# Flat slot schedule for the attention and projection work interleaved with the expert loop, and a finer split of the stick-breaking softmax on the Vector engine

A Trainium2 kernel in raw Bass, reviewed for correctness before it was run.

## The reference

~~~python
import jax, jax.numpy as jnp
from jax import lax
import numpy as np
D_MODEL = 1024
BATCH = 1
SEQ = 256
DEPTH = 2
N_META = 16
N_A_LAYERS = DEPTH // 2
N_B_LAYERS = DEPTH - N_A_LAYERS
N_HEADS = 8
HEAD_DIM = D_MODEL // N_HEADS
N_KV_HEADS = 2
GROUP = N_HEADS // N_KV_HEADS
ROPE_THETA = 500000.0
IDX_HEADS = 4
IDX_DIM = 64
INDEX_TOPK = 256
Q_BLOCK = 128
PEER_HEADS = 8
PEER_QUERY_DIM = 256
PEER_HALF = PEER_QUERY_DIM // 2
N_KEYS = 128
N_EXPERTS = N_KEYS * N_KEYS
PEER_TOPK = 16
PEER_CHUNK = 128
RMS_EPS = 1e-6
A_Q = N_HEADS * HEAD_DIM
A_K = N_KV_HEADS * HEAD_DIM
A_V = N_KV_HEADS * HEAD_DIM
A_QI = IDX_HEADS * IDX_DIM
A_KI = IDX_DIM
A_WI = IDX_HEADS
A_COLS = A_Q + A_K + A_V + A_QI + A_KI + A_WI
A_SPLITS = [A_Q, A_Q + A_K, A_Q + A_K + A_V, A_Q + A_K + A_V + A_QI, A_Q + A_K + A_V + A_QI + A_KI]
kernel_name = "yoco_dsa_stickbreak_peer_meta"
def rms_norm(x, gain):
    xf = x.astype(jnp.float32)
    y = xf * lax.rsqrt(jnp.mean(xf * xf, axis=-1, keepdims=True) + RMS_EPS)
    return (y * gain.astype(jnp.float32)).astype(x.dtype)
def partial_rope(x, pos):
    d = x.shape[-1]
    r = d // 4
    half = r // 2
    inv = ROPE_THETA ** (-jnp.arange(half, dtype=jnp.float32) * 2.0 / r)
    ang = pos[:, None] * inv[None, :]
    cos = jnp.cos(ang)[None, :, None, :]
    sin = jnp.sin(ang)[None, :, None, :]
    xf = x.astype(jnp.float32)
    x1 = xf[..., :half]
    x2 = xf[..., half:r]
    out = jnp.concatenate([x1 * cos - x2 * sin, x2 * cos + x1 * sin, xf[..., r:]], axis=-1)
    return out.astype(x.dtype)
def to_blocks(a):
    b, t = a.shape[:2]
    a = a.reshape((b, t // Q_BLOCK, Q_BLOCK) + a.shape[2:])
    return jnp.moveaxis(a, 1, 0)
def from_blocks(a):
    a = jnp.moveaxis(a, 0, 1)
    return a.reshape((a.shape[0], a.shape[1] * a.shape[2]) + a.shape[3:])
def dsa_attention(hn, w_in, q_gain, k_gain, w_o, pos, topk):
    b, t, _ = hn.shape
    proj = hn @ w_in
    q, k, v, qi, ki, wi = jnp.split(proj, A_SPLITS, axis=-1)
    q = partial_rope(rms_norm(q.reshape(b, t, N_HEADS, HEAD_DIM), q_gain), pos)
    k = partial_rope(rms_norm(k.reshape(b, t, N_KV_HEADS, HEAD_DIM), k_gain), pos)
    v = v.reshape(b, t, N_KV_HEADS, HEAD_DIM)
    qi = partial_rope(qi.reshape(b, t, IDX_HEADS, IDX_DIM), pos) * (IDX_DIM ** -0.5)
    ki = partial_rope(ki.reshape(b, t, 1, IDX_DIM), pos)[:, :, 0]
    wi = wi * (IDX_HEADS ** -0.5)
    key_pos = jnp.arange(t)
    gather = jax.vmap(lambda a, i: a[i])
    def block(args):
        qb, qib, wib, t0 = args
        qpos = t0 + jnp.arange(Q_BLOCK)
        causal = key_pos[None, :] <= qpos[:, None]
        score = jnp.einsum('bqhd,bsd->bqhs', qib.astype(jnp.float32), ki.astype(jnp.float32))
        score = jnp.einsum('bqhs,bqh->bqs', jax.nn.relu(score), wib.astype(jnp.float32))
        score = jnp.where(causal[None], score, -jnp.inf)
        _, sel = lax.top_k(score, topk)
        valid = sel <= qpos[None, :, None]
        k_sel = gather(k, sel)
        v_sel = gather(v, sel)
        qg = qb.reshape(b, Q_BLOCK, N_KV_HEADS, GROUP, HEAD_DIM)
        logits = jnp.einsum('bqhgd,bqnhd->bqhgn', qg, k_sel).astype(jnp.float32) * (HEAD_DIM ** -0.5)
        logits = jnp.where(valid[:, :, None, None, :], logits, -jnp.inf)
        p = jax.nn.softmax(logits, axis=-1).astype(v.dtype)
        o = jnp.einsum('bqhgn,bqnhd->bqhgd', p, v_sel)
        return o.reshape(b, Q_BLOCK, N_HEADS * HEAD_DIM)
    starts = jnp.arange(t // Q_BLOCK) * Q_BLOCK
    o = lax.map(block, (to_blocks(q), to_blocks(qi), to_blocks(wi), starts))
    return from_blocks(o) @ w_o
def stick_breaking_attention(hn, w_q, w_o, k, v):
    b, t, _ = hn.shape
    q = (hn @ w_q).reshape(b, t, N_KV_HEADS, GROUP, HEAD_DIM)
    key_pos = jnp.arange(t)
    def block(args):
        qb, t0 = args
        qpos = t0 + jnp.arange(Q_BLOCK)
        causal = key_pos[None, :] < qpos[:, None]
        z = jnp.einsum('bqhgd,bshd->bhgqs', qb, k).astype(jnp.float32) * (HEAD_DIM ** -0.5)
        log_keep = jnp.where(causal, jax.nn.log_sigmoid(-z), 0.0)
        between = lax.cumsum(log_keep, axis=4, reverse=True) - log_keep
        a = jnp.where(causal, jnp.exp(jax.nn.log_sigmoid(z) + between), 0.0).astype(v.dtype)
        o = jnp.einsum('bhgqs,bshd->bqhgd', a, v)
        return o.reshape(b, Q_BLOCK, N_HEADS * HEAD_DIM)
    starts = jnp.arange(t // Q_BLOCK) * Q_BLOCK
    o = lax.map(block, (to_blocks(q), starts))
    return from_blocks(o) @ w_o
def peer_ffn(hn, w_q, subkeys, u, v):
    b, t, d = hn.shape
    n = b * t
    xt = hn.reshape(n, d)
    q = (xt @ w_q).reshape(n, PEER_HEADS, 2, PEER_HALF)
    s = jnp.einsum('nhcd,ckd->nhck', q, subkeys).astype(jnp.float32)
    s_top, i_top = lax.top_k(s, PEER_TOPK)
    cand = s_top[:, :, 0, :, None] + s_top[:, :, 1, None, :]
    cand_id = i_top[:, :, 0, :, None] * N_KEYS + i_top[:, :, 1, None, :]
    best, pick = lax.top_k(cand.reshape(n, PEER_HEADS, PEER_TOPK * PEER_TOPK), PEER_TOPK)
    ids = jnp.take_along_axis(cand_id.reshape(n, PEER_HEADS, PEER_TOPK * PEER_TOPK), pick, axis=-1)
    g = jax.nn.softmax(best, axis=-1).astype(hn.dtype)
    n_chunks = n // PEER_CHUNK
    def chunk(args):
        xc, ic, gc = args
        u_sel = u[ic]
        v_sel = v[ic]
        act = jax.nn.gelu(jnp.einsum('cd,ced->ce', xc, u_sel), approximate=False) * gc
        return jnp.einsum('ce,ced->cd', act, v_sel)
    out = lax.map(chunk, (xt.reshape(n_chunks, PEER_CHUNK, d),
                          ids.reshape(n_chunks, PEER_CHUNK, PEER_HEADS * PEER_TOPK),
                          g.reshape(n_chunks, PEER_CHUNK, PEER_HEADS * PEER_TOPK)))
    return out.reshape(b, t, d)
def setup_inputs(seed: int = 0) -> dict:
    key = jax.random.key(seed)
    ks = jax.random.split(key, 20)
    f32 = jnp.float32
    hd = N_HEADS * HEAD_DIM
    def nrm(k, shape, scale):
        return jax.random.normal(k, shape, f32) * scale
    def gain(k, shape):
        return 1.0 + 0.02 * jax.random.normal(k, shape, f32)
    return {
        "x": nrm(ks[0], (BATCH, SEQ, D_MODEL), 1.0),
        "meta_tokens": nrm(ks[1], (N_META, D_MODEL), 1.0),
        "a_norm": gain(ks[2], (N_A_LAYERS, D_MODEL)),
        "a_w_in": nrm(ks[3], (N_A_LAYERS, D_MODEL, A_COLS), D_MODEL ** -0.5),
        "a_q_norm": gain(ks[4], (N_A_LAYERS, HEAD_DIM)),
        "a_k_norm": gain(ks[5], (N_A_LAYERS, HEAD_DIM)),
        "a_w_o": nrm(ks[6], (N_A_LAYERS, hd, D_MODEL), hd ** -0.5),
        "kv_norm": gain(ks[7], (D_MODEL,)),
        "kv_w": nrm(ks[8], (D_MODEL, 2 * N_KV_HEADS * HEAD_DIM), D_MODEL ** -0.5),
        "b_norm": gain(ks[9], (N_B_LAYERS, D_MODEL)),
        "b_w_q": nrm(ks[10], (N_B_LAYERS, D_MODEL, hd), D_MODEL ** -0.5),
        "b_w_o": nrm(ks[11], (N_B_LAYERS, hd, D_MODEL), hd ** -0.5),
        "ffn_norm": gain(ks[12], (DEPTH, D_MODEL)),
        "peer_w_q": nrm(ks[13], (DEPTH, D_MODEL, PEER_HEADS * PEER_QUERY_DIM), D_MODEL ** -0.5),
        "peer_subkeys": nrm(ks[14], (DEPTH, 2, N_KEYS, PEER_HALF), PEER_HALF ** -0.5),
        "peer_u": nrm(ks[15], (DEPTH, N_EXPERTS, D_MODEL), D_MODEL ** -0.5),
        "peer_v": nrm(ks[16], (DEPTH, N_EXPERTS, D_MODEL), 0.1),
    }
def reference(x, meta_tokens, a_norm, a_w_in, a_q_norm, a_k_norm, a_w_o, kv_norm, kv_w,
              b_norm, b_w_q, b_w_o, ffn_norm, peer_w_q, peer_subkeys, peer_u, peer_v):
    b, s, d = x.shape
    t = s + N_META
    t_pad = -(-t // Q_BLOCK) * Q_BLOCK
    h = jnp.concatenate([jnp.broadcast_to(meta_tokens[None].astype(x.dtype), (b, N_META, d)), x], axis=1)
    h = jnp.pad(h, ((0, 0), (0, t_pad - t), (0, 0)))
    pos = jnp.arange(t_pad, dtype=jnp.float32)
    topk = min(INDEX_TOPK, s // 4)
    shared_k = None
    shared_v = None
    for layer in range(DEPTH):
        if layer < N_A_LAYERS:
            h = h + dsa_attention(rms_norm(h, a_norm[layer]), a_w_in[layer], a_q_norm[layer],
                                  a_k_norm[layer], a_w_o[layer], pos, topk)
        else:
            j = layer - N_A_LAYERS
            h = h + stick_breaking_attention(rms_norm(h, b_norm[j]), b_w_q[j], b_w_o[j], shared_k, shared_v)
        h = h + peer_ffn(rms_norm(h, ffn_norm[layer]), peer_w_q[layer], peer_subkeys[layer],
                         peer_u[layer], peer_v[layer])
        if layer == N_A_LAYERS - 1:
            kv = (rms_norm(h, kv_norm) @ kv_w).reshape(b, t_pad, 2 * N_KV_HEADS, HEAD_DIM)
            shared_k, shared_v = jnp.split(kv, 2, axis=2)
    return h[:, N_META:N_META + s]
_drawn_inputs = setup_inputs
def setup_inputs(seed=0):
    import zlib
    import numpy as np
    out = dict(_drawn_inputs(seed))
    spreads = {}
    factors = {'a_q_norm': 8.0, 'a_k_norm': 8.0, 'kv_norm': 4.544, 'b_norm': 8.0, 'ffn_norm': 5.525}
    for name, (base, spread) in spreads.items():
        noise = np.random.default_rng([zlib.crc32(name.encode()), seed]).standard_normal(out[name].shape)
        drawn = base * np.exp(spread * noise) if base else spread * noise
        out[name] = __import__('jax').numpy.asarray(drawn.astype(out[name].dtype))
    for name, factor in factors.items():
        out[name] = (out[name] * factor).astype(out[name].dtype)
    return out
~~~

## The kernel before

This version passed the check below.

Parts that the change does not touch are left out, as marked.

~~~python
from contextlib import ExitStack
import concourse.bass as bass
from concourse import mybir
F32 = mybir.dt.float32
U32 = mybir.dt.uint32
ALU = mybir.AluOpType
ACT = mybir.ActivationFunctionType
AX = mybir.AxisListType
P = 128
D = 1024
KC = D // P
META = 16
TILES = 3
NT = [META, P, P]
OFF = [0, META, META + P]
T = META + 2 * P
KEYS = [META, META + P, T]
HEADS = 8
KV = 2
GROUP = HEADS // KV
IDX_HEADS = 4
TOPK = 64
Q_COLS = HEADS * 128
A_COLS = 1860
EXPERTS = 16384
NKEYS = 128
SEL = 16
GT = 16
SCALE = 128.0 ** -0.5
IDX_SCALE = 1.0 / 16.0
EPS = 1e-6
NEG = -1.0e30
MASKED = -3.0e38
TAKEN = -3.4e38
TAKEN_BELOW = -3.2e38
WB = 6
RING = 8
LAG = 11
XC = META + P
class Chain:
    def __init__(self, eng, sem):
        self.eng, self.sem, self.n = eng, sem, 0
    def mark(self, ins):
        self.n += 1
        ins.then_inc(self.sem, 1)
    def need(self):
        self.eng.wait_ge(self.sem, self.n)
    def do(self, ins):
        self.mark(ins)
        self.need()
def build(nc, x, meta, a_norm, a_w_in, a_q_norm, a_k_norm, a_w_o, kv_norm, kv_w, b_norm, b_w_q, b_w_o,
# ... lines 52 to 54 left out
    with ExitStack() as ctx:
        def sb(name, cols, dt=F32, rows=P):
            return ctx.enter_context(nc.sbuf_tensor(name, [rows, cols], dt))
        def sem(name):
            return ctx.enter_context(nc.semaphore(name))
        bank = ctx.enter_context(nc.psum_tensor("banks", [P, 8, 512], F32))
# ... lines 61 to 73 left out
        QT = qt_t[:, :].rearrange("p (s m n) -> p s m n", s=2, n=XC)
        qm_t = sb("meta_queries_T", 2 * P)
        QM = qm_t[:, :].rearrange("p (c m) -> p c m", c=2)
# ... lines 77 to 79 left out
        XR = xr_t[:, :].rearrange("p (i d) -> p i d", d=D)
        dg_t = sb("diagonals", 16 * P)
        DG = dg_t[:, :].rearrange("p (k m) -> p k m", m=P)
        l_t = sb("logits", GROUP * T)
        L = l_t[:, :].rearrange("p (h k) -> p h k", k=T)
# ... lines 85 to 87 left out
        SC, WK = e_t[:, 0:T], e_t[:, T:2 * T]
# ... lines 89 to 93 left out
        PT = pt_t[:, :].rearrange("p (j m) -> p j m", m=512)
        TMP = pt_t[:, 0:1280]
# ... lines 96 to 98 left out
        PJ = {(1, "all"): s_t[:, 0:1920], (0, "k"): xr_t[:, 0:1920], (0, "q"): xr_t[:, 0:Q_COLS],
              (2, "k"): re_t[:, 256:2176], (2, "q"): xr_t[:, 2 * D:2 * D + Q_COLS]}
        PJ = {k: a.rearrange("p (b d) -> p b d", d=P) for k, a in PJ.items()}
        XH = sb("x_norm", D)
        grow = sb("ffn_gain_row", D)
        V_t = sb("values", TILES * 256)
        V = V_t[:, :].rearrange("p (i d) -> p i d", d=256)
# ... lines 106 to 111 left out
        WI = WI_t[:, :].rearrange("p (i h) -> p i h", i=TILES)
        BIAS = sb("bias", T)
        BIAS0 = sb("bias_T0", META)
        LATER = sb("later", T + 1)
        rope_t = sb("rope", TILES * 48)
        RO = rope_t[:, :].rearrange("p (i c) -> p i c", c=48)
# ... lines 118 to 127 left out
        XS = sb("select_tokens", P)
        XSEL = sb("tokens_of_rows", META)
# ... lines 130 to 139 left out
        OH = sb("one_hot", 2 * 256)
        id_f = sb("id_f", 3 * SEL)
        IDS = [sb(f"ids{p}", SEL, U32) for p in range(4)]
        nb0 = sb("minus_best", 1)
        GE = sb("gate_exp", SEL)
        GS = sb("gate_sum", 2)
        GA = [sb(f"gates{p}", SEL) for p in range(4)]
        DOT = [sb(f"dots{p}", SEL) for p in range(2)]
        GL = sb("gelu", SEL)
        AV = [sb(f"activations{p}", SEL) for p in range(2)]
        SSQ = sb("sum_squares", 11)
        MS = sb("mean_squares", 11)
        RT = sb("roots", 11)
        RS = sb("rstd", 11)
# ... lines 154 to 218 left out
        NORM = {("a", 1): 0, ("a", 0): 1, ("a", 2): 2, ("f0", 1): 3, ("f0", 0): 4, ("f0", 2): 5,
                ("b", 0): 6, ("b", 1): 7, ("f1", 1): 8, ("b", 2): 9, ("f1", 2): 10}
        XTC = [2, 4, 6, 8, 10, 12, 14, 18, 20, 24, 26]
        GAIN = {"a": 0, "kv": 1, "b": 2, "f0": 3, "f1": 4}
        PARTS = {(1, "all"): 1, (0, "k"): 2, (2, "k"): 3, (2, "q"): 4, (0, "q"): 5}
        WITH_Q = {(1, "all"): 1, (2, "q"): 2, (0, "q"): 3}
        WITH_K = {(1, "all"): 1, (0, "k"): 2, (2, "k"): 3}
        ATT = {(0, 1): 0, (0, 0): 1, (0, 2): 2, (1, 1): 3, (1, 2): 4}
        STEPS = {(0, 1): 0, (0, 2): 24, (1, 1): 48, (1, 2): 84}
        STREAM = ([("a_wo", m) for m in range(8)] + [("pq0", m) for m in range(16)]) * 2 + \
                 ([("kv", m) for m in range(4)] + [("b_wq", m) for m in range(8)] +
                  [("b_wo", m) for m in range(8)] + [("pq1", m) for m in range(16)]) * 2
        EVENTS = {}
        for _l, _i in ((0, 1), (0, 2), (1, 1), (1, 2)):
            for _k, _m in ((("pq", 4),) if _l == 0 else (("kv", 2), ("bq", 2), ("pq", 4))):
                for _q in range(_m):
                    EVENTS[_l, _i, _k, _q] = len(EVENTS)
        SCORES = {}
        for _l, _i, _n in ((0, 1, 4), (0, 2, 4), (0, 0, 1), (1, 1, 4), (1, 2, 4)):
            for _q in range(_n):
                SCORES[_l, _i, _q] = len(SCORES)
        WO_CHUNK = {(0, 1): 0, (0, 2): 2, (1, 1): 4, (1, 2): 6}
        PBANK = {(1, "all"): 0, (0, "k"): 6, (2, "k"): 6, (0, "q"): 6, (2, "q"): 6}
        KBANK = [4, 2, 6]
        def turn_bank(l, i, g, j):
            return 2 * g + j if (l, i) == (0, 1) else (0, 4, 5)[j]
        def pv_bank(l, i, g):
            return 4 + g if (l, i) == (0, 1) else 3
        def logit_banks(l, i, g):
            n, keys = NT[i], KEYS[i]
            if (l, i) == (0, 1):
                return bank[:n, 2 * g:2 * g + 2, :].rearrange("p b (t k) -> p (b t) k", k=256)[:, :, :keys]
            return bank[:n, 0:4, :keys]
        def weights_at(l, i, g):
            return XH[:, :].rearrange("p (j m) -> p j m", m=512) if (l, i, g) == (0, 1, 1) else PT
        def logits_at(l, i, g):
            return R4 if (l, i, g) == (0, 1, 1) else L
        PTD = {(0, 1): 0, (0, 2): 2, (1, 1): 4, (1, 2): 6}
        FIN = {(0, 1): 1, (0, 0): 2, (0, 2): 3, (1, 1): 4, (1, 2): 5}
        HEAD_RANGE = {"all": (0, 10), "q": (0, 8), "k": (8, 10)}
        def first_block(l, i, kind):
            at = {"wo": 0, "pq": 8} if l == 0 else {"kv": 0, "bq": 4, "wo": 12, "pq": 20}
            return STEPS[l, i] + at[kind]
        GROUPS = ([(0, 1, j) for j in range(8)] + [(0, 0, 0)] + [(0, 2, j) for j in range(8)] +
                  [(1, 1, j) for j in range(8)] + [(1, 2, j) for j in range(8)])
        NG = len(GROUPS)
        ROUTE_STEPS = 9
        ROUTE_AT = {}
        for _m in range(1, NG):
            for _p in range(ROUTE_STEPS):
                _at = max(16 * (_m - 1) - 3, 0) + _p
                ROUTE_AT.setdefault(divmod(_at, 16), []).append((_m, _p))
        ENDS = {7: (0, 1), 8: (0, 0), 16: (0, 2), 24: (1, 1), 32: (1, 2)}
        def half_work(l, i, g, slots=(0, 0, 2, 4, 6, 7)):
            return [(k, name, l, i, g) for k, name in zip(slots, ("logits", "soft_a", "soft_b", "turn", "turned", "pv"))]
        def norm_work(k, kind, i):
            return [(k, "norm", kind, i), (k + 1, "xhT", kind, i), (k + 2, "xT", kind, i)]
        def blocks_work(name, what, blocks, slots):
            return [(k, name, *what, m) for m, k in zip(blocks, slots, strict=True)]
        def attention_b(i):
            wo = [("wo", (1, i)), ("pq", (1, i))]
            return {1: ((norm_work(2, "b", 0) if i == 1 else []) + norm_work(4 if i == 1 else 3, "b", i) +
                        blocks_work("kv", (i,), range(0, 4), (8, 10, 12, 14))),
                    2: blocks_work("bq", (i,), range(0, 8), (0, 1, 3, 5, 7, 10, 12, 14)),
                    3: half_work(1, i, 0),
                    4: half_work(1, i, 1) + blocks_work(*wo[0], range(0, 4), (8, 10, 12, 14)) +
                       [(15, "res", 1, i, 0)],
                    5: (blocks_work(*wo[0], range(4, 8), (0, 2, 4, 6)) + [(7, "res", 1, i, 1)] +
                        norm_work(8, "f1", i) + [(10, "xrow", 1, i)] + blocks_work(*wo[1], range(0, 3), (11, 13, 15))),
                    6: blocks_work(*wo[1], range(3, 11), (0, 2, 4, 6, 9, 11, 13, 15)) +
                       [(2, "scores", 1, i, 0), (11, "scores", 1, i, 1)],
                    7: blocks_work(*wo[1], range(11, 16), (0, 1, 3, 5, 6)) +
                       [(2, "scores", 1, i, 2), (8, "scores", 1, i, 3)]}
        wo_a, pq_a = ("wo", (0, 2)), ("pq", (0, 2))
        work = {(0, 1, 1): ([(1, "qk", 2, "q"), (2, "qkT", 2, "q"), (3, "qk_out", 2, "q"),
                             (4, "qk", 0, "q"), (5, "qkT", 0, "q"), (6, "qk_out", 0, "q")] +
                            half_work(0, 0, 0, (8, 8, 8, 9, 9, 10)) + half_work(0, 0, 1, (11, 11, 11, 12, 12, 13))),
                (0, 1, 2): half_work(0, 2, 0),
                (0, 1, 3): half_work(0, 2, 1) + blocks_work(*wo_a, range(0, 4), (8, 10, 12, 14)),
                (0, 1, 4): ([(0, "res", 0, 2, 0)] + blocks_work(*wo_a, range(4, 8), (1, 3, 5, 6)) + [(7, "res", 0, 2, 1)] +
                            norm_work(8, "f0", 0) + [(9, "xrow0"), (10, "xrow", 0, 0)] +
                            norm_work(10, "f0", 2) + [(12, "xrow", 0, 2)] + blocks_work(*pq_a, range(0, 2), (13, 15))),
                (0, 1, 5): blocks_work(*pq_a, range(2, 10), (0, 2, 4, 6, 9, 11, 13, 15)) +
                           [(4, "scores", 0, 2, 0), (13, "scores", 0, 2, 1)],
                (0, 1, 6): blocks_work(*pq_a, range(10, 16), (0, 1, 3, 4, 5, 6)) +
                           [(3, "scores", 0, 2, 2), (7, "scores", 0, 2, 3), (7, "scores", 0, 0, 0)]}
        for l, i, nxt in ((0, 2, 1), (1, 1, 2)):
            for j, steps in attention_b(nxt).items():
                work[l, i, j] = steps
        def gaps(steps, n, slot):
            for k, name, *what in work.get(GROUPS[n], ()):
                if k == slot and name in steps:
                    steps[name](*what)
        block = ctx.enter_context(nc.Block())
        @block.sync
        def _(sp):
            sp.dma_start(hx[:, 1, :], x[0, 0:P, :]).then_inc(s_x[1], 16)
            sp.dma_start(hx[:META, 0, :], meta).then_inc(s_x[0], 16)
            for n, g in enumerate((a_norm[0], kv_norm, b_norm[0], ffn_norm[0], ffn_norm[1])):
                sp.dma_start(g_rows[8 * n:8 * n + 8, :], g.rearrange("(c p) -> c p", p=P)).then_inc(s_small, 16)
            sp.dma_start(sk_rows, peer_subkeys.rearrange("l c k d -> k (l c) d")).then_inc(s_small, 16)
            w_rows = a_w_in[0].rearrange("(c p) n -> p c n", p=P)
            for c in range(KC):
                sp.dma_start(w_q[:, c, :], w_rows[:, c, 0:Q_COLS]).then_inc(s_win[c], 16)
                sp.dma_start(w_r[:, c, :], w_rows[:, c, Q_COLS:A_COLS]).then_inc(s_win[c], 16)
                if c == 0:
                    sp.dma_start(hx[:, 2, :], x[0, P:2 * P, :]).then_inc(s_x[2], 16)
                if c == 1:
                    sp.dma_start(RO[:META, 0, :], rope[0:META, :]).then_inc(s_rope, 16)
                    sp.dma_start(RO[:, 1:3, :], rope[META:T, :].rearrange("(i p) c -> p i c", p=P)).then_inc(s_rope, 16)
                    sp.dma_start(qg[:, :], a_q_norm.broadcast_to([P, P])).then_inc(s_rope, 16)
                    sp.dma_start(kg[:, :], a_k_norm.broadcast_to([P, P])).then_inc(s_rope, 16)
            sp.dma_start(grow[:, :], ffn_norm[0:1].broadcast_to([P, D])).then_inc(s_grow, 16)
            rows = {"a_wo": a_w_o[0], "b_wo": b_w_o[0], "pq0": peer_w_q[0], "pq1": peer_w_q[1], "kv": kv_w,
                    "b_wq": b_w_q[0]}
            rows = {k: w.rearrange("(c p) n -> p c n", p=P) for k, w in rows.items()}
            for b, (kind, m) in enumerate(STREAM):
                if b >= WB:
                    sp.wait_ge(s_wbu, b - WB + 1)
                if b == STEPS[1, 1]:
                    sp.wait_ge(s_xr, 3)
                    sp.dma_start(grow[:, :], ffn_norm[1:2].broadcast_to([P, D])).then_inc(s_grow, 16)
                at, cols = 2 * (m % 4), 512 * (m // 4)
                sp.dma_start(wb[:, b % WB, :, :], rows[kind][:, at:at + 2, cols:cols + 512]).then_inc(s_wb[b % WB], 16)
            for i in (1, 2):
                sp.wait_ge(s_fin, FIN[1, i])
                sp.dma_start(out[0, (i - 1) * P:i * P, :], hx[:, i, :]).then_inc(s_out, 16)
            sp.wait_ge(s_out, 32)
        @block.gpsimd
        def _(pool):
            c = Chain(pool, s_constp)
# ... lines 350 to 359 left out
            pool.tensor_copy(XS[:GT, :].rearrange("p (h t) -> p h t", t=GT),
                             ident[:GT, :GT].unsqueeze(1).broadcast_to([GT, HEADS, GT]))
            pool.affine_select(out=LATER[:, :], in_=LATER[:, :], compare_op=ALU.is_ge, fill=MASKED,
                               base=P + META, pattern=[[-1, T + 1]], channel_multiplier=1)
# ... lines 364 to 368 left out
            pool.sem_inc(s_const, 1)
            def gather(table, ids, k, slot):
                pool.indirect_dma_start(
                    out=ring[:, slot, :], out_offset=None, in_=table,
                    in_offset=bass.IndirectOffsetOnAxis(ap=ids[:, k:k + 1], axis=0)).then_inc(s_ld[slot], 16)
            def u_rows_of(n, k):
                if k == 0:
# ... lines 376 to 393 left out
        def _(act):
            c = Chain(act, s_actc)
            A = act.activation
            def norm(kind, i):
                k, n = NORM[kind, i], NT[i]
                if k:
# ... lines 400 to 406 left out
                else:
                    act.wait_ge(s_res, WO_CHUNK[0 if kind == "f0" else 1, i or 2] + 2)
                A(XH[:n, :], hx[:n, i, :], ACT.Square, accum_out=SSQ[:n, k:k + 1]).then_inc(s_ssq, 1)
                act.wait_ge(s_ms, k + 1)
# ... lines 411 to 413 left out
            def project(i, part):
# ... lines 415 to 425 left out
                ins.then_inc(s_pj, 1)
            def qk(i, part):
                n, h0, h1 = NT[i], *HEAD_RANGE[part]
                act.wait_ge(s_hms, PARTS[i, part])
                A(hs[:n, 20 + h0:20 + h1], hs[:n, h0:h1], ACT.Sqrt).then_inc(s_hroot, 1)
            def qk_out(i, part):
                n = NT[i]
                act.wait_ge(s_qkT, PARTS[i, part])
# ... lines 434 to 436 left out
            def select(i):
                n = NT[i]
                act.wait_ge(s_idx, i)
                A(R4[:n, :, :KEYS[i]], bank[:n, 0:4, :KEYS[i]], ACT.Relu, scale=IDX_SCALE).then_inc(s_relu, 1)
            def soft(l, i, g):
                n, keys, t = NT[i], KEYS[i], ATT[l, i]
# ... lines 443 to 447 left out
                else:
                    c.do(A(E4[:n, :, :keys], E4[:n, :, :keys], ACT.Exp, scale=-1.0))
                    A(E4[:n, :, :keys], E4[:n, :, :keys], ACT.Ln, bias=1.0).then_inc(s_e2, 1)
                    act.wait_ge(s_e3, u - 6 + 1)
                    A(L[:n, :, :keys], L[:n, :, :keys], ACT.Exp).then_inc(s_probb, 1)
            def turned(l, i, g):
                n, u = NT[i], 2 * ATT[l, i] + g
                act.wait_ge(s_PTp, u + 1)
                A(weights_at(l, i, g)[:n, i, :GROUP * n], bank[:n, turn_bank(l, i, g, i), :GROUP * n], ACT.Copy).then_inc(s_PT, 1)
            def pv(l, i, g):
                n, u = NT[i], 2 * ATT[l, i] + g
                act.wait_ge(s_pv, u + 1)
                A(oT[i][:, GROUP * g:GROUP * (g + 1), :],
                  bank[:, pv_bank(l, i, g), :GROUP * n].rearrange("p (h n) -> p h n", n=n), ACT.Copy).then_inc(s_oT, 1)
            def pq(l, i, m):
                if m % 4 < 3:
                    return
                q, e, se = m // 4, EVENTS[l, i, "pq", m // 4], SCORES[l, i, m // 4]
                w = XC if (l, i) == (0, 2) else P
                b = 2 + 2 * (e % 2)
                act.wait_ge(s_wbu, first_block(l, i, "pq") + m + 1)
                if se:
                    act.wait_ge(s_s, se - 1)
# ... lines 471 to 473 left out
                A(QT[:, q % 2, :, 0:w].rearrange("p (b m) n -> p b m n", b=2), src, ACT.Copy).then_inc(s_ev, 1)
            def scores(l, i, q):
                se = SCORES[l, i, q]
                act.wait_ge(s_s, se + 1)
# ... lines 478 to 483 left out
                A(S0[:, 2 * q:2 * q + 2, :], bank[:, q % 2, :].rearrange("p (h k) -> p h k", h=2), ACT.Copy).then_inc(s_S, 1)
            def kv(i, m):
                if m < 3:
                    return
                e = EVENTS[1, i, "kv", 0]
                act.wait_ge(s_wbu, first_block(1, i, "kv") + 4)
                a, w = (0, META + P) if i == 1 else (META + P, P)
                A(kT[:, :, a:a + w], bank[:, 2:4, :w], ACT.Copy).then_inc(s_ev, 1)
                if i == 1:
                    A(V[:META, 0, :], bank[:META, 5, 0:256], ACT.Copy)
                A(V[:, i, :], bank[:, 4, 0:256], ACT.Copy).then_inc(s_ev, 1)
            def bq(i, m):
                if m % 4 < 3:
                    return
                e = EVENTS[1, i, "bq", m // 4]
                act.wait_ge(s_wbu, first_block(1, i, "bq") + m + 1)
                A(qT[i][:, m - 3:m + 1, :], bank[:, 2 + 2 * (e % 2), :].rearrange("p (h n) -> p h n", n=P), ACT.Copy).then_inc(s_ev, 1)
            gap = {"norm": norm, "qk": qk, "qk_out": qk_out, "soft_a": soft, "turned": turned,
# ... lines 502 to 561 left out
        def _(dve):
# ... lines 563 to 568 left out
            def inverse_root(dst, ms, root, tmp):
# ... lines 570 to 573 left out
                return tt(dst, dst, tmp, ALU.mult)
            def norm(kind, i):
                k, n = NORM[kind, i], NT[i]
                dve.wait_ge(s_ssq, k + 1)
                ts(MS[:n, k:k + 1], SSQ[:n, k:k + 1], 1.0 / D, EPS, ALU.mult, ALU.add).then_inc(s_ms, 1)
                dve.wait_ge(s_root, k + 1)
                inverse_root(RS[:n, k:k + 1], MS[:n, k:k + 1], RT[:n, k:k + 1], nt_[:n, 0:1]).then_inc(s_rstd, 1)
            def xt(kind, i):
                k, n = NORM[kind, i], NT[i]
                o = META if i else 0
# ... lines 584 to 589 left out
                for hf in range(2):
                    dve.wait_ge(s_xhT, 2 * k + hf + 1)
                    src = bank[:, 4 + hf, :4 * n].rearrange("p (c n) -> p c n", n=n)
                    for gain, dst in outs:
                        a = GAIN[gain] * 8 + 4 * hf
                        tt(dst[:, 4 * hf:4 * hf + 4, o:o + n], src,
                           gcol[:, a:a + 4].unsqueeze(2).broadcast_to([P, 4, n]), ALU.mult).then_inc(s_xT, 1)
            def xrow(l, i):
                n = NT[i]
                dve.wait_ge(s_grow, 16 * (l + 1))
                if i == 0:
                    dve.wait_ge(s_xr0, 1)
                    tt(XR[:, 0, :], bank[:, 0:2, :].rearrange("p b n -> p (b n)"), grow[:, :], ALU.mult).then_inc(s_xr, 1)
                    return
                dve.wait_ge(s_xh, NORM[("f0", "f1")[l], i] + 1)
                tt(XR[:, i, :], XH[:, :], grow[:, :], ALU.mult).then_inc(s_xr, 1)
            def rotate(view, i, hd, at, heads):
# ... lines 607 to 616 left out
                tt(a, t[0], t[1], ALU.subtract)
                return tt(b, t[2], t[3], ALU.add)
            def project(i, part):
                n, b = NT[i], PBANK[i, part] + (2 if part == "all" else 0)
                dve.wait_ge(s_proj, PARTS[i, part])
                dve.tensor_copy(PJ[i, part][:n, 8:10, :], bank[:n, b, 0:256].rearrange("p (b d) -> p b d", d=P))
                dve.tensor_copy(V[:n, i, :], bank[:n, b, 256:512]).then_inc(s_pjd, 1)
            def qk(i, part):
                n, p, pj = NT[i], PARTS[i, part], PJ[i, part]
                h0, h1 = HEAD_RANGE[part]
                heads = h1 - h0
                dve.wait_ge(s_pj, p)
                if part != "q":
                    dve.wait_ge(s_pjd, WITH_K[i, part])
                qk = pj[:n, h0:h1, :]
                ms, rs, rt, tmp = (hs[:n, 10 * m + h0:10 * m + h1] for m in range(4))
                if p > 1:
# ... lines 634 to 636 left out
                sq = TMP[:n, :heads * P].rearrange("p (h d) -> p h d", d=P)
                c.do(tt(sq, qk, qk, ALU.mult))
                c.do(dve.reduce_sum(ms, sq, AX.X))
                ts(ms, ms, 1.0 / P, EPS, ALU.mult, ALU.add).then_inc(s_hms, 1)
# ... lines 641 to 646 left out
                c.do(inverse_root(rs, ms, rt, tmp))
                c.do(tt(qk, qk, rs.unsqueeze(2).broadcast_to([n, heads, P]), ALU.mult))
                if part != "k":
                    ins = tt(pj[:n, 0:8, :], pj[:n, 0:8, :], qg[:n, :].unsqueeze(1).broadcast_to([n, 8, P]), ALU.mult)
                if part != "q":
                    ins = tt(pj[:n, 8:10, :], pj[:n, 8:10, :], kg[:n, :].unsqueeze(1).broadcast_to([n, 2, P]), ALU.mult)
                c.do(ins)
                rotate(qk, i, 16, 0, heads).then_inc(s_roped, 1)
            def k_out(i, part):
                n, b = NT[i], KBANK[i]
# ... lines 657 to 665 left out
                dve.sem_inc(s_qkd, 1)
            def later(i, strict):
                a = P + META - OFF[i] + strict
                return LATER[:NT[i], a:a + KEYS[i]]
            def select(i):
                n, keys = NT[i], KEYS[i]
                dve.wait_ge(s_relu, i)
                c.do(ts(SC[:n, :keys], R4[:n, 0, :keys], WI[:n, i, 0:1], None, ALU.mult))
                for h in range(1, IDX_HEADS):
                    c.do(stt(SC[:n, :keys], R4[:n, h, :keys], WI[:n, i, h:h + 1], SC[:n, :keys], ALU.mult, ALU.add))
                c.do(tt(SC[:n, :keys], SC[:n, :keys], later(i, 0), ALU.min))
                for r in range(TOPK // 8):
                    src, dst = (SC, WK) if r % 2 == 0 else (WK, SC)
                    c.do(dve.max(m8[:n, :], src[:n, :keys]))
                    c.do(dve.match_replace(dst[:n, :keys], m8[:n, :], src[:n, :keys], TAKEN))
                c.do(ts(BIAS[:n, :keys], dst[:n, :keys], TAKEN_BELOW, NEG, ALU.is_gt, ALU.mult))
                c.do(tt(BIAS[:n, :keys], BIAS[:n, :keys], later(i, 0), ALU.min))
            def turned(l, i, g):
                n, u = NT[i], 2 * ATT[l, i] + g
                if i:
                    dve.wait_ge(s_PTp, u + 1)
                    for j in range(i):
                        kn = NT[j]
                        ins = dve.tensor_copy(weights_at(l, i, g)[:kn, j, :GROUP * n], bank[:kn, turn_bank(l, i, g, j), :GROUP * n])
                    ins.then_inc(s_PTd, 1)
            def soft_a(l, i, g):
                n, keys = NT[i], KEYS[i]
                u, r = 2 * ATT[l, i] + g, 12 * g
                z = logits_at(l, i, g)[:n, :, :keys]
                dve.wait_ge(s_logit, u + 1)
                if l == 0:
                    bias = BIAS[:n, :keys] if i else BIAS0[:n, :]
                    stt(z, logit_banks(l, i, g), SCALE, bias.unsqueeze(1).broadcast_to([n, GROUP, keys]),
                        ALU.mult, ALU.add).then_inc(s_zread, 1)
                    dve.wait_ge(s_zread, u + 1)
                    c.do(dve.reduce_max(red[:n, r:r + 4], z, AX.X))
                    tt(z, z, red[:n, r:r + 4].unsqueeze(2).broadcast_to([n, GROUP, keys]), ALU.subtract).then_inc(s_e1, 1)
                else:
                    ts(z, logit_banks(l, i, g), SCALE, None, ALU.mult).then_inc(s_zread, 1)
                    dve.wait_ge(s_zread, u + 1)
                    stt(E4[:n, :, :keys], z, -1.0, z, ALU.mult, ALU.max).then_inc(s_e1, 1)
            def soft_b(l, i, g):
                n, keys = NT[i], KEYS[i]
                u, r = 2 * ATT[l, i] + g, 12 * g
                z = logits_at(l, i, g)[:n, :, :keys]
                dve.wait_ge(s_e2, u + 1)
                if l == 0:
                    c.do(dve.reduce_sum(red[:n, r + 4:r + 8], z, AX.X))
                    c.do(dve.reciprocal(red[:n, r + 8:r + 12], red[:n, r + 4:r + 8]))
                    tt(z, z, red[:n, r + 8:r + 12].unsqueeze(2).broadcast_to([n, GROUP, keys]), ALU.mult).then_inc(s_prob, 1)
                    return
                e, cs = E4[:n, :, :keys], C4[:n, :, :keys]
                c.do(stt(e, z, 0.0, e, ALU.max, ALU.add))
                mask = later(i, 1).unsqueeze(1).broadcast_to([n, GROUP, keys])
                c.do(stt(e, mask, 0.0, e, ALU.is_gt, ALU.mult))
                for h in range(GROUP):
                    ins = dve.tensor_tensor_scan(C4[:n, h, 0:keys][:, ::-1], ones[:n, :].broadcast_to([n, keys]),
                                                 E4[:n, h, 0:keys][:, ::-1], 0.0, ALU.mult, ALU.add)
                c.do(ins)
                c.do(tt(z, z, cs, ALU.subtract))
                tt(z, z, mask, ALU.min).then_inc(s_e3, 1)
            def res(l, i, m):
                q = WO_CHUNK[l, i] + m
                dve.wait_ge(s_wo, q + 1)
                d = slice(512 * m, 512 * m + 512)
                if (l, i) == (0, 2):
                    tt(hx[:META, 0, d], hx[:META, 0, d], bank[:META, 4, :], ALU.add)
                tt(hx[:, i, d], hx[:, i, d], bank[:, 3 + 2 * m, :], ALU.add).then_inc(s_res, 1)
            gap = {"norm": norm, "xT": xt, "qk": qk, "soft_a": soft_a, "soft_b": soft_b, "turned": turned, "res": res,
                   "xrow": xrow}
            for i in (1, 0, 2):
                norm("a", i)
                xt("a", i)
            dve.wait_ge(s_rope, 64)
            project(1, "all")
            qk(1, "all")
            project(0, "k")
            qk(0, "k")
            k_out(1, "all")
            k_out(0, "k")
            select(1)
            for g in range(2):
                soft_a(0, 1, g)
            for g in range(2):
                soft_b(0, 1, g)
            project(2, "k")
            for g in range(2):
                turned(0, 1, g)
            qk(2, "k")
            res(0, 1, 0)
            k_out(2, "k")
            res(0, 1, 1)
            norm("f0", 1)
            xt("f0", 1)
            xrow(0, 1)
            select(2)
            def route(m, p):
                l, i, j = GROUPS[m]
                s0 = S0[:, j if i else 8, :]
                if p:
                    c.need()
                if p == 0:
                    dve.wait_ge(s_S, SCORES[l, i, j // 2] + 1)
                    for h in range(2):
                        ins = dve.max(top[:, 16 * h:16 * h + 8], s0[:, P * h:P * h + P])
                    c.mark(ins)
                elif p == 1:
                    for h in range(2):
                        s, t = slice(P * h, P * h + P), slice(16 * h, 16 * h + 8)
                        dve.max_index(top_i[:, t], top[:, t], s0[:, s])
                        ins = dve.match_replace(S1[:, s], top[:, t], s0[:, s], TAKEN)
                    c.mark(ins)
                elif p == 2:
                    for h in range(2):
                        ins = dve.max(top[:, 16 * h + 8:16 * h + 16], S1[:, P * h:P * h + P])
                    c.mark(ins)
                elif p == 3:
                    for h in range(2):
                        s, t = slice(P * h, P * h + P), slice(16 * h + 8, 16 * h + 16)
                        dve.max_index(top_i[:, t], top[:, t], S1[:, s])
                    a = top[:, 0:16].unsqueeze(2).broadcast_to([P, 16, 16])
                    b = top[:, 16:32].unsqueeze(1).broadcast_to([P, 16, 16])
                    c.mark(tt(cand[:, :].rearrange("p (a b) -> p a b", b=16), a, b, ALU.add))
                elif p == 4:
                    c.do(dve.max(best[:, 0:8], cand[:, :]))
                    dve.max_index(pick[:, 0:8], best[:, 0:8], cand[:, :])
                    c.mark(dve.match_replace(cand2[:, :], best[:, 0:8], cand[:, :], TAKEN))
                elif p == 5:
                    c.do(dve.max(best[:, 8:16], cand2[:, :]))
                    dve.max_index(pick[:, 8:16], best[:, 8:16], cand2[:, :])
                    ts(nb0[:, :], best[:, 0:1], -1.0, None, ALU.mult).then_inc(s_best, 1)
                elif p == 6:
# ... lines 798 to 800 left out
                    c.do(dve.tensor_copy(top_f[:, :], top_i[:, :]))
                    c.mark(dve.tensor_copy(pick_f[:, :], pick_a[:, :]))
                elif p == 7:
                    oh = OH[:, :].rearrange("p (k a) -> p k a", a=16)
                    c.do(tt(oh, pick_f[:, :].unsqueeze(2).broadcast_to([P, 32, 16]),
                            iota16[:, :].unsqueeze(1).broadcast_to([P, 32, 16]), ALU.is_equal))
                    for h in range(2):
                        ins = tt(oh[:, 16 * h:16 * h + 16, :], oh[:, 16 * h:16 * h + 16, :],
                                 top_f[:, 16 * h:16 * h + 16].unsqueeze(1).broadcast_to([P, 16, 16]), ALU.mult)
                    c.mark(ins)
                else:
                    c.do(dve.reduce_sum(id_f[:, 0:32], OH[:, :].rearrange("p (k a) -> p k a", a=16), AX.X))
                    c.do(stt(id_f[:, 32:48], id_f[:, 0:16], float(NKEYS), id_f[:, 16:32], ALU.mult, ALU.add))
                    if m >= 4:
                        dve.wait_ge(s_vused, 16 * (m - 3))
# ... lines 816 to 831 left out
            for n in range(NG):
                x_row = XR[:, GROUPS[n][1], :]
                for k in range(16):
                    slot = k % RING
                    dve.wait_ge(s_ld[slot], 16 * (2 * n + k // RING + 1))
                    if 16 * n + k:
                        dve.wait_ge(s_dots, 16 * n + k)
                    stt(ring[:, slot, :], ring[:, slot, :], 1.0, x_row, ALU.mult, ALU.mult,
                        accum_out=DOT[n % 2][:, k:k + 1]).then_inc(s_dots, 1)
                    if n and k == 0:
# ... lines 842 to 852 left out
        def _(pe):
# ... lines 854 to 921 left out
            def select(i):
# ... lines 923 to 927 left out
                ins.then_inc(s_idx, 1)
            def logits(l, i, g):
                n, keys = NT[i], KEYS[i]
                if l == 1 and g == 0:
                    pe.wait_ge(s_ev, EVENTS[1, i, "bq", 1] + 1)
                    pe.wait_ge(s_S, SCORES[(0, 0, 0) if i == 1 else (1, 1, 3)] + 1)
                for h in range(GROUP):
                    ins = mm(logit_banks(l, i, g)[:, h, :], qT[i][:, GROUP * g + h, :], kT[:, g, :keys], start=True, stop=True)
                ins.then_inc(s_logit, 1)
            def turn(l, i, g):
                n, u = NT[i], 2 * ATT[l, i] + g
                if l == 0:
# ... lines 940 to 946 left out
                ins.then_inc(s_PTp, 1)
            def pv(l, i, g):
                n, u = NT[i], 2 * ATT[l, i] + g
                pe.wait_ge(s_PT, u + 1)
# ... lines 951 to 962 left out
            def two_banks(e):
                if e >= 2:
                    pe.wait_ge(s_ev, e - 1)
                return 2 + 2 * (e % 2)
            def wo(l, i, m):
                b, hf = first_block(l, i, "wo") + m, m // 4
                if (l, i) == (0, 2) and m == 4:
# ... lines 970 to 977 left out
                if m % 4 == 3:
                    pe.wait_ge(s_wbu, b + 1)
                    pe.sem_inc(s_wo, 1)
            def pq(l, i, m):
                o, w = (0, META + P) if (l, i) == (0, 2) else (META, P)
                b, e = first_block(l, i, "pq") + m, EVENTS[l, i, "pq", m // 4]
                if m == 0:
                    pe.wait_ge(s_xT, XTC[NORM[("f0", "f1")[l], i]])
                to = two_banks(e) if m % 4 == 0 else 2 + 2 * (e % 2)
                ws = weights(b)
# ... lines 988 to 993 left out
                ins.then_inc(s_wbu, 1)
            def scores(l, i, q):
                se = SCORES[l, i, q]
                if se:
                    pe.wait_ge(s_S, se)
                pe.wait_ge(s_ev, EVENTS[l, i or 2, "pq", q if i else 3] + 1)
                for k in range(4 if i else 2):
                    qs = QM[:, k, :] if i == 0 else QT[:, q % 2, k, :][:, META:XC] if (l, i) == (0, 2) else QT[:, q % 2, k, 0:P]
                    ins = mm(bank[:, q % 2, P * k:P * k + P], qs, skT[:, 2 * l + k % 2, :], start=True, stop=True)
                ins.then_inc(s_s, 1)
            def xrow0():
                pe.wait_ge(s_xh, NORM["f0", 0] + 1)
                for m in range(2):
                    ins = mm(bank[:, m, :], XS[:META, :], XH[:META, 512 * m:512 * m + 512], start=True, stop=True)
                ins.then_inc(s_xr0, 1)
            def kv(i, m):
                b, e = first_block(1, i, "kv") + m, EVENTS[1, i, "kv", 0]
                if m == 0:
# ... lines 1012 to 1024 left out
                ins.then_inc(s_wbu, 1)
            def bq(i, m):
                b, e = first_block(1, i, "bq") + m, EVENTS[1, i, "bq", m // 4]
                to = two_banks(e) if m % 4 == 0 else 2 + 2 * (e % 2)
# ... lines 1029 to 1070 left out
            def v_sum(n, k):
# ... lines 1072 to 1077 left out
                pe.wait_ge(s_DG, 16 * n + k + 1)
                pe.wait_ge(s_ld[slot], 16 * (2 * n + k // RING + 1))
                first = k == 0 and (n == 0 or n - 1 in ENDS)
                for m in range(2):
# ... lines 1082 to 1089 left out
_INS = ["x", "meta_tokens", "a_norm", "a_w_in", "a_q_norm", "a_k_norm", "a_w_o", "kv_norm", "kv_w", "b_norm",
# ... lines 1091 to 1100 left out
def kernel(**inputs):
# ... lines 1102 to 1107 left out
    for name in _INS + ["rope"]:
        a = _rope_table() if name == "rope" else _np.ascontiguousarray(inputs[name])
        arrays[f"in_{name}_dram"] = a
        args.append(nc.dram_tensor(f"in_{name}_dram", a.shape, _mybir.dt.from_np(a.dtype), kind="ExternalInput").ap())
    args.append(nc.dram_tensor("out_0_dram", (1, 2 * P, D), F32, kind="ExternalOutput").ap())
# ... lines 1113 to 1116 left out
~~~

## The change

The per-group tables of gap work become flat slot lists per tile, folded onto `GROUPS` by `first + slot // 16`, so that attention, projection and score steps spread more evenly between the expert dot products. For layer 1, the long Vector step `soft_b` becomes `soft_b`, `soft_c` and `soft_d` in consecutive slots: masked softplus, reverse scan, subtract and mask. The `Chain` carries ordering between the pieces through `mark` and `need`, so a single slot holds less Vector work and the gather ring keeps moving.

~~~diff
--- before.py
+++ after.py
@@ -268,44 +268,43 @@
             for _p in range(ROUTE_STEPS):
                 _at = max(16 * (_m - 1) - 3, 0) + _p
                 ROUTE_AT.setdefault(divmod(_at, 16), []).append((_m, _p))
         ENDS = {7: (0, 1), 8: (0, 0), 16: (0, 2), 24: (1, 1), 32: (1, 2)}
-        def half_work(l, i, g, slots=(0, 0, 2, 4, 6, 7)):
-            return [(k, name, l, i, g) for k, name in zip(slots, ("logits", "soft_a", "soft_b", "turn", "turned", "pv"))]
+        def half_work(l, i, g, slots):
+            return [(k, name, l, i, g) for k, name in zip(slots, ("logits", "soft_a", "soft_b", "turn", "turned", "pv"))] + \
+                ([(slots[2] + 1, "soft_c", l, i, g), (slots[2] + 2, "soft_d", l, i, g)] if l else [])
         def norm_work(k, kind, i):
             return [(k, "norm", kind, i), (k + 1, "xhT", kind, i), (k + 2, "xT", kind, i)]
         def blocks_work(name, what, blocks, slots):
             return [(k, name, *what, m) for m, k in zip(blocks, slots, strict=True)]
+        def attention_a():
+            wo, pq = ("wo", (0, 2)), ("pq", (0, 2))
+            return ([(17, "qk", 2, "q"), (18, "qkT", 2, "q"), (19, "qk_out", 2, "q"),
+                     (20, "qk", 0, "q"), (21, "qkT", 0, "q"), (22, "qk_out", 0, "q")] +
+                    half_work(0, 0, 0, (24, 24, 24, 25, 25, 26)) + half_work(0, 0, 1, (27, 27, 27, 28, 28, 29)) +
+                    half_work(0, 2, 0, (31, 31, 33, 35, 37, 38)) + half_work(0, 2, 1, (40, 40, 42, 44, 46, 47)) +
+                    blocks_work(*wo, range(0, 4), (48, 51, 53, 56)) + [(58, "res", 0, 2, 0)] +
+                    blocks_work(*wo, range(4, 8), (59, 61, 64, 67)) + [(69, "res", 0, 2, 1)] +
+                    norm_work(70, "f0", 0) + [(71, "xrow0"), (72, "xrow", 0, 0)] +
+                    norm_work(72, "f0", 2) + [(74, "xrow", 0, 2)] +
+                    blocks_work(*pq, range(16), (75, 77, 79, 81, 83, 84, 86, 88, 90, 92, 94, 96, 98, 100, 102, 104)) +
+                    [(84, "scores", 0, 2, 0), (91, "scores", 0, 2, 1), (98, "scores", 0, 2, 2), (106, "scores", 0, 2, 3),
+                     (106, "scores", 0, 0, 0)])
         def attention_b(i):
-            wo = [("wo", (1, i)), ("pq", (1, i))]
-            return {1: ((norm_work(2, "b", 0) if i == 1 else []) + norm_work(4 if i == 1 else 3, "b", i) +
-                        blocks_work("kv", (i,), range(0, 4), (8, 10, 12, 14))),
-                    2: blocks_work("bq", (i,), range(0, 8), (0, 1, 3, 5, 7, 10, 12, 14)),
-                    3: half_work(1, i, 0),
-                    4: half_work(1, i, 1) + blocks_work(*wo[0], range(0, 4), (8, 10, 12, 14)) +
-                       [(15, "res", 1, i, 0)],
-                    5: (blocks_work(*wo[0], range(4, 8), (0, 2, 4, 6)) + [(7, "res", 1, i, 1)] +
-                        norm_work(8, "f1", i) + [(10, "xrow", 1, i)] + blocks_work(*wo[1], range(0, 3), (11, 13, 15))),
-                    6: blocks_work(*wo[1], range(3, 11), (0, 2, 4, 6, 9, 11, 13, 15)) +
-                       [(2, "scores", 1, i, 0), (11, "scores", 1, i, 1)],
-                    7: blocks_work(*wo[1], range(11, 16), (0, 1, 3, 5, 6)) +
-                       [(2, "scores", 1, i, 2), (8, "scores", 1, i, 3)]}
-        wo_a, pq_a = ("wo", (0, 2)), ("pq", (0, 2))
-        work = {(0, 1, 1): ([(1, "qk", 2, "q"), (2, "qkT", 2, "q"), (3, "qk_out", 2, "q"),
-                             (4, "qk", 0, "q"), (5, "qkT", 0, "q"), (6, "qk_out", 0, "q")] +
-                            half_work(0, 0, 0, (8, 8, 8, 9, 9, 10)) + half_work(0, 0, 1, (11, 11, 11, 12, 12, 13))),
-                (0, 1, 2): half_work(0, 2, 0),
-                (0, 1, 3): half_work(0, 2, 1) + blocks_work(*wo_a, range(0, 4), (8, 10, 12, 14)),
-                (0, 1, 4): ([(0, "res", 0, 2, 0)] + blocks_work(*wo_a, range(4, 8), (1, 3, 5, 6)) + [(7, "res", 0, 2, 1)] +
-                            norm_work(8, "f0", 0) + [(9, "xrow0"), (10, "xrow", 0, 0)] +
-                            norm_work(10, "f0", 2) + [(12, "xrow", 0, 2)] + blocks_work(*pq_a, range(0, 2), (13, 15))),
-                (0, 1, 5): blocks_work(*pq_a, range(2, 10), (0, 2, 4, 6, 9, 11, 13, 15)) +
-                           [(4, "scores", 0, 2, 0), (13, "scores", 0, 2, 1)],
-                (0, 1, 6): blocks_work(*pq_a, range(10, 16), (0, 1, 3, 4, 5, 6)) +
-                           [(3, "scores", 0, 2, 2), (7, "scores", 0, 2, 3), (7, "scores", 0, 0, 0)]}
-        for l, i, nxt in ((0, 2, 1), (1, 1, 2)):
-            for j, steps in attention_b(nxt).items():
-                work[l, i, j] = steps
+            wo, pq = ("wo", (1, i)), ("pq", (1, i))
+            return ((norm_work(18, "b", 0) if i == 1 else []) + norm_work(20 if i == 1 else 19, "b", i) +
+                    blocks_work("kv", (i,), range(0, 4), (24, 26, 28, 30)) +
+                    blocks_work("bq", (i,), range(0, 8), (32, 33, 35, 37, 39, 41, 43, 45)) +
+                    half_work(1, i, 0, (47, 47, 51, 55, 57, 58)) + half_work(1, i, 1, (60, 60, 64, 68, 70, 71)) +
+                    blocks_work(*wo, range(0, 4), (72, 74, 76, 78)) + [(80, "res", 1, i, 0)] +
+                    blocks_work(*wo, range(4, 8), (80, 82, 84, 86)) + [(88, "res", 1, i, 1)] +
+                    norm_work(89, "f1", i) + [(91, "xrow", 1, i)] +
+                    blocks_work(*pq, range(16), (92, 94, 95, 97, 98, 100, 101, 103, 104, 106, 107, 109, 110, 112, 113, 115)) +
+                    [(99, "scores", 1, i, 0), (105, "scores", 1, i, 1), (111, "scores", 1, i, 2), (117, "scores", 1, i, 3)])
+        work = {}
+        for first, steps in ((0, attention_a()), (9, attention_b(1)), (17, attention_b(2))):
+            for slot, *what in steps:
+                work.setdefault(GROUPS[first + slot // 16], []).append((slot % 16, *what))
         def gaps(steps, n, slot):
             for k, name, *what in work.get(GROUPS[n], ()):
                 if k == slot and name in steps:
                     steps[name](*what)
@@ -713,16 +712,24 @@
                     c.do(dve.reduce_sum(red[:n, r + 4:r + 8], z, AX.X))
                     c.do(dve.reciprocal(red[:n, r + 8:r + 12], red[:n, r + 4:r + 8]))
                     tt(z, z, red[:n, r + 8:r + 12].unsqueeze(2).broadcast_to([n, GROUP, keys]), ALU.mult).then_inc(s_prob, 1)
                     return
-                e, cs = E4[:n, :, :keys], C4[:n, :, :keys]
+                e = E4[:n, :, :keys]
                 c.do(stt(e, z, 0.0, e, ALU.max, ALU.add))
                 mask = later(i, 1).unsqueeze(1).broadcast_to([n, GROUP, keys])
-                c.do(stt(e, mask, 0.0, e, ALU.is_gt, ALU.mult))
+                c.mark(stt(e, mask, 0.0, e, ALU.is_gt, ALU.mult))
+            def soft_c(l, i, g):
+                n, keys = NT[i], KEYS[i]
+                c.need()
                 for h in range(GROUP):
                     ins = dve.tensor_tensor_scan(C4[:n, h, 0:keys][:, ::-1], ones[:n, :].broadcast_to([n, keys]),
                                                  E4[:n, h, 0:keys][:, ::-1], 0.0, ALU.mult, ALU.add)
-                c.do(ins)
+                c.mark(ins)
+            def soft_d(l, i, g):
+                n, keys = NT[i], KEYS[i]
+                z, cs = logits_at(l, i, g)[:n, :, :keys], C4[:n, :, :keys]
+                mask = later(i, 1).unsqueeze(1).broadcast_to([n, GROUP, keys])
+                c.need()
                 c.do(tt(z, z, cs, ALU.subtract))
                 tt(z, z, mask, ALU.min).then_inc(s_e3, 1)
             def res(l, i, m):
                 q = WO_CHUNK[l, i] + m
@@ -730,9 +737,10 @@
                 d = slice(512 * m, 512 * m + 512)
                 if (l, i) == (0, 2):
                     tt(hx[:META, 0, d], hx[:META, 0, d], bank[:META, 4, :], ALU.add)
                 tt(hx[:, i, d], hx[:, i, d], bank[:, 3 + 2 * m, :], ALU.add).then_inc(s_res, 1)
-            gap = {"norm": norm, "xT": xt, "qk": qk, "soft_a": soft_a, "soft_b": soft_b, "turned": turned, "res": res,
+            gap = {"norm": norm, "xT": xt, "qk": qk, "soft_a": soft_a, "soft_b": soft_b, "soft_c": soft_c, "soft_d": soft_d,
+                   "turned": turned, "res": res,
                    "xrow": xrow}
             for i in (1, 0, 2):
                 norm("a", i)
                 xt("a", i)
~~~

## The check

The check is the build for the chip, then a run in the instruction-level simulator with its race detector on. The run must end, and the outputs must be finite and agree with the reference within bounds. The ways it can end:

A. it passes
B. a data race: two accesses to the same memory (SBUF, PSUM or DRAM) that nothing orders, a PSUM bank conflict among them
C. a semaphore race: a wait that different increments can meet, or an increment or clear that is not ordered with a wait and can change what the wait sees
D. deadlock or hang: instructions wait on each other for ever, whether the build finds the cycle, the simulator stops, or the run times out
E. NaN or inf turns up in an output or on the way
F. wrong values: finite, but they differ from the reference by more than the check allows
G. a read of memory that was never written or still holds another tile's data, or an access out of bounds
H. the build refuses the kernel: no space, an operand or instruction that the hardware rules do not allow, or a check of the builder such as low-precision accumulation
I. the chip stops the program with an error

## The review, before the run

**Chain across the split.** `soft_b` now ends in `c.mark(...)`, and `soft_c` and `soft_d` begin with `c.need()`. Route steps in between only raise `c.n`, so `need` waits for at least the softmax mark. `E4` to scan, scan to `C4`, and `C4` to subtract are all ordered. Nothing visible writes `E4`, `C4` or `L` between these slots in layer 1. The final `s_e3` increment still follows both Vector writes.

**Weight stream.** Blocks are still consumed in the order wo, pq for layer 0 and kv, bq, wo, pq for layer 1. `first_block` and `STREAM` are unchanged. Safe.

**Scores and S0.** In `attention_b`, pq events end at slots 97, 103, 109 and 115, and scores run at 99, 105, 111 and 117. Routing for j=7 of the preceding tile reads S0 at 93 and 94, before slot 117 rewrites it. In `attention_a`, scores at 84, 91, 98 and 106 follow events at 81, 88, 96 and 104. Routing of group 8 starts at 109. The two QT halves are covered by `act.wait_ge(s_s, se - 1)`. Safe.

**PSUM banks.** Logits, turn and pv of g=0 (47 to 58) precede those of g=1 (60 to 71), and wo starts at 72. xrow0 at 71 and xrow at 72 still precede scores at 84. Relative order matches the old table. `res` and wo block 4 share slot 80, but they use banks 3 and 5.

**XR and the gain row.** `xrow` for layer 1 runs at 91, before groups 17 and 25 need it. `s_xr` reaches 3 at slot 74. Safe.

**ScalarE blocking across a group boundary.** This place deserves the least trust. ScalarE still maps only `"soft_a": soft`. In layer 1 that one function runs Exp and Ln, then `act.wait_ge(s_e3, u - 6 + 1)`, then the last Exp. ScalarE is in order, so from the `soft_a` slot until VectorE finishes `soft_d` it does nothing else.

- Old table: `soft_a` at slot 0 and all of `soft_b` at slot 2 of the same group, so the window held no group boundary.
- New g=0: `soft_a` at 47 (slot 15 of group first+2), `soft_d` at 53 (slot 5 of group first+3).
- New g=1: `soft_a` at 60 (slot 12 of group first+3), `soft_d` at 66 (slot 2 of group first+4).

Both windows contain a boundary. There the finished group's dots need a Gelu (`GL`) and a gate multiply into `AV`. Gelu is ScalarE work and can only start after the sixteenth dot. VectorE's loop has a once-per-group step for the preceding group, `if n and k == 0:`, placed right after the first dot. Its body is not shown. The natural content is to wait for that Gelu and form `AV`.

For tile (1,1), g=0:
1. ScalarE enters `soft` at group 11 slot 15 and waits for `s_e3`.
2. VectorE reaches group 12, k=0, and waits for the Gelu of group 11.
3. That Gelu sits behind `soft` in ScalarE's stream.
4. `soft_d` is five slots further on in VectorE's stream.

That is a closed cycle. Issuing Gelu ahead of the gaps at slot 15 would save g=0 but not g=1. There `soft` is issued at slot 12, before the group's last dots exist.

Two further paths point the same way. Routing step 5 raises `s_best` at slot 2, and its gate exponent presumably runs on ScalarE inside the g=0 window. If `AV` is late, the diagonals and `v_sum` stall, and Pool's value gathers may hold back the row gathers that VectorE needs.

The layer 0 half at 31 to 33 also crosses a boundary. There `soft` need not wait for `soft_b`, so it should not lock.

**Numerics.** The arithmetic and its order are unchanged, and so are shapes and operands.

Chances: A 22, B 3, C 1, D 70, E 1, F 1, G 1, H 1, I 0.
Forecast: D

## The result

The version deadlocked.

~~~text
DeadlockException: Deadlock detected!
simulate(): machine quiescent with 6 timeline(s) still parked — deadlock:
  core 0 I-11641: parked on SemWait { wait: SyncWait { sync_type: semaphore, id: 184, ant_name: Some("s_DG"), wait_mode: sem_ge_imm, wait_value: Some(185), wait_reg: None }, receive_overhead_ns: 12 }
  core 0 I-1946: parked on SemWait { wait: SyncWait { sync_type: semaphore, id: 181, ant_name: Some("s_dots"), wait_mode: sem_ge_imm, wait_value: Some(194), wait_reg: None }, receive_overhead_ns: 8 }
  core 0 I-211: parked on SemWait { wait: SyncWait { sync_type: semaphore, id: 119, ant_name: Some("s_wbu"), wait_mode: sem_ge_imm, wait_value: Some(61), wait_reg: None }, receive_overhead_ns: 0 }
  core 0 I-5155: parked on SemWait { wait: SyncWait { sync_type: semaphore, id: 148, ant_name: Some("s_e3"), wait_mode: sem_ge_imm, wait_value: Some(1), wait_reg: None }, receive_overhead_ns: 8 }
  core 0 I-5157: parked on DeviceAcquire { device: Engine { engine: Activation, component: WAIT_STAGE }, role: OTHER, parts: DeviceParts { mask: 65535, mode: 0 } }
  core 0 I-7741: parked on SemWait { wait: SyncWait { sync_type: semaphore, id: 182, ant_name: Some("s_gelu"), wait_mode: sem_ge_imm, wait_value: Some(24), wait_reg: None }, receive_overhead_ns: 11 }
  Core 0: ACT waits for DVE, DVE waits for ACT.
  Core 0: ACT is stuck at I-5155 (Activation, kernel.py:451): s_e3 (Sem148) is 0 and must be >= 1. DVE I-7796 (TensorTensor, kernel.py:733) would add 1, but comes 36 instructions after I-7741, where DVE is stuck; 3 more instructions would add to it.
  Core 0: DVE is stuck at I-7741 (EventSemaphore, just before kernel.py:833): s_gelu (Sem182) is 23 and must be >= 24. ACT I-5158 (Activation, kernel.py:529) would add 1, but comes 3 instructions after I-5155, where ACT is stuck; 42 more instructions would add to it.
  Core 0: PE is stuck at I-11641 (EventSemaphore, just before kernel.py:1090): s_DG (Sem184) is 184 and must be >= 185. ACT I-5161 (Activation, kernel.py:536) would add 1, but comes 5 instructions after I-5155, where ACT is stuck; 343 more instructions would add to it.
  Core 0: SP is stuck at I-211 (DMACopy, kernel.py:341): s_wbu (Sem119) is 60 and must be >= 61. PE I-11762 (Matmult, kernel.py:982) would add 1, but comes 93 instructions after I-11641, where PE is stuck; 59 more instructions would add to it.
[cut]
~~~

## The repair

A later version passed the same check. Against the failing version:

~~~diff
--- before.py
+++ after.py
@@ -441,20 +441,22 @@
                 n, keys, t = NT[i], KEYS[i], ATT[l, i]
                 u = 2 * t + g
                 act.wait_ge(s_e1, u + 1)
                 if l == 0:
                     z = logits_at(l, i, g)[:n, :, :keys]
                     A(z, z, ACT.Exp).then_inc(s_e2, 1)
                 else:
                     c.do(A(E4[:n, :, :keys], E4[:n, :, :keys], ACT.Exp, scale=-1.0))
                     A(E4[:n, :, :keys], E4[:n, :, :keys], ACT.Ln, bias=1.0).then_inc(s_e2, 1)
-                    act.wait_ge(s_e3, u - 6 + 1)
-                    A(L[:n, :, :keys], L[:n, :, :keys], ACT.Exp).then_inc(s_probb, 1)
+            def soft_d(l, i, g):
+                n, keys, u = NT[i], KEYS[i], 2 * ATT[l, i] + g
+                act.wait_ge(s_e3, u - 6 + 1)
+                A(L[:n, :, :keys], L[:n, :, :keys], ACT.Exp).then_inc(s_probb, 1)
             def turned(l, i, g):
                 n, u = NT[i], 2 * ATT[l, i] + g
                 act.wait_ge(s_PTp, u + 1)
                 A(weights_at(l, i, g)[:n, i, :GROUP * n], bank[:n, turn_bank(l, i, g, i), :GROUP * n], ACT.Copy).then_inc(s_PT, 1)
             def pv(l, i, g):
                 n, u = NT[i], 2 * ATT[l, i] + g
                 act.wait_ge(s_pv, u + 1)
                 A(oT[i][:, GROUP * g:GROUP * (g + 1), :],
                   bank[:, pv_bank(l, i, g), :GROUP * n].rearrange("p (h n) -> p h n", n=n), ACT.Copy).then_inc(s_oT, 1)
@@ -491,19 +493,19 @@
                 if i == 1:
                     A(V[:META, 0, :], bank[:META, 5, 0:256], ACT.Copy)
                 A(V[:, i, :], bank[:, 4, 0:256], ACT.Copy).then_inc(s_ev, 1)
             def bq(i, m):
                 if m % 4 < 3:
                     return
                 e = EVENTS[1, i, "bq", m // 4]
                 act.wait_ge(s_wbu, first_block(1, i, "bq") + m + 1)
                 A(qT[i][:, m - 3:m + 1, :], bank[:, 2 + 2 * (e % 2), :].rearrange("p (h n) -> p h n", n=P), ACT.Copy).then_inc(s_ev, 1)
-            gap = {"norm": norm, "qk": qk, "qk_out": qk_out, "soft_a": soft, "turned": turned,
+            gap = {"norm": norm, "qk": qk, "qk_out": qk_out, "soft_a": soft, "soft_d": soft_d, "turned": turned,
                    "pv": pv, "pq": pq, "scores": scores, "kv": kv, "bq": bq}
             act.wait_ge(s_const, 2)
             for i in (1, 0, 2):
                 norm("a", i)
             project(1, "all")
             qk(1, "all")
             project(0, "k")
             qk(0, "k")
             qk_out(1, "all")
~~~

## Which parts matter

Each of these was run through the same check:

- only the part of the repair at lines 450 to 451 (from `act.wait_ge(s_e3, u - 6 + 1)`) of the failing version: deadlocked, as before

## Why

**Which trip.** ScalarE is stuck on `act.wait_ge(s_e3, u - 6 + 1)`, attached to the last Exp of `soft`, and needs 1. So `u` is 6. With `u = 2 * t + g` and `ATT[1, 1] = 3`, that is tile (1, 1), `g = 0`. `attention_b(1)` starts at group 9 and places this half with slots `(47, 47, 51, 55, 57, 58)`. Its `soft_a` is therefore at group 11, slot 15. `soft_b`, `soft_c` and `soft_d` fall at 51, 52 and 53, which are group 12, slots 3, 4 and 5.

**What VectorE waits for.** `s_gelu` is 23, one instruction would add 1 and 42 more exist. That makes 66, two per group over the 33 groups. The 24th is therefore the second Gelu of group 11, and VectorE waits for it once group 12 has begun. Other counts agree: `s_DG` stands at 184 = 16 · 11 + 8, and a parked wait wants `s_dots` 194 = 16 · 12 + 2.

**Code order.**
- ScalarE: Exp and Ln of `soft`, then the Exp waiting for `s_e3` (I-5155), then three instructions later the Gelu (I-5158).
- VectorE: `soft_a` of this half, then the wait for `s_gelu >= 24` (I-7741), then 36 instructions later the `s_e3` increment (I-7796) at the end of `soft_d`.

ScalarE's Exp needs an increment that lies behind VectorE's wait. VectorE's wait needs a Gelu that lies behind ScalarE's Exp. Neither can move.

The other stuck waits follow from these. PE needs `s_DG >= 185`, which ScalarE raises at I-5161, behind the same Exp. SP needs `s_wbu >= 61`, which PE would raise. The waiter on `s_dots` is not named in the printed part.

**Why the change caused it.** In the old table `soft_a` stood at slot 0 and the whole of `soft_b` at slot 2 of the same group. ScalarE's wait for `s_e3` therefore closed before any group boundary. The change moved the two ends into different groups and split only VectorE's half. ScalarE still ran Exp, Ln and the final Exp as one step at the `soft_a` slot. The `soft_d` entries from `half_work` were skipped on ScalarE, because its `gap` had no such name.

**The repair.** It moves the `s_e3` wait and the final Exp into a ScalarE function `soft_d`, and adds `"soft_d": soft_d` to ScalarE's `gap`. ScalarE then leaves `soft` after the Ln, reaches the Gelu, and takes the last Exp at slot 53, where VectorE raises `s_e3`. For `g = 1` it moves from slot 60 to 66. This cures the cycle: the Exp still waits for `s_e3` and still raises `s_probb`, and no wait was dropped.

Both pieces belong to the cure. The part at lines 450 to 451 alone still deadlocked. By the code it defines a `soft_d` that nothing calls, so the last Exp and its `s_probb` increment are never issued. That this is what blocked that run is inferred, since its message is not shown. The `gap` line alone was not run. No line of the repair is unrelated.

**Not settled.** The evidence does not show whether `g = 1` would also have locked, because the run stopped at `g = 0`. By slot order its window, from group 12 slot 12 to group 13 slot 2, has the same shape.

## On a chip

It would hang on a chip too. The Trainium skill's page "TensorE: Matmul & The Clock Gate" says the ScalarE and VectorE queues are strict FIFO, so the Gelu cannot pass the waiting Exp, and "Debugging Trainium Hangs" lists unsatisfiable semaphore waits as a cause of hangs. No chip run is shown.

## The review in hindsight

The forecast was right, and so was the cause. The deciding step was to look at the engine that the change did not split: "ScalarE still maps only `"soft_a": soft`", and then to turn slots into groups, 47 to group first+2 slot 15 and 53 to group first+3 slot 5. The four-step cycle it wrote for tile (1,1), g=0 is the one in the tool's message.

One detail is off. The review speaks of a single Gelu per group that "can only start after the sixteenth dot". The totals in the message give two per group, and only the second one matters here. Where that Gelu stands relative to the gap work of slot 15 was in lines left out, and the review rightly kept both cases open. The run shows it behind the Exp, so g=0 already locks.

Of the two further paths, the `s_best` one is not borne out by anything printed. The stall of the diagonals did occur, as PE's wait on `s_DG`, but as a consequence of the cycle and not as a second cause.

## What to carry to other kernels

When a step shared by two engines is split or moved on one of them, split its counterpart on the other, or list everything that the unsplit side now delays while it waits. Convert slots into positions in each engine's instruction stream, and look for any wait in the other direction between the two ends of the window, such as a once-per-group handshake. In a table that skips unknown names, check that each engine with work in a new step has an entry for it.
